# A change to a kernel

A Trainium2 kernel in Tile. Each change is traced through the code before it is run; then its result is given, and at the end why.

## The inputs

From the reference program:

~~~python
D_MODEL = 1024
BATCH = 1
SEQ = 1024
DEPTH = 2
A_WIDTH = 512
A_CONV = 3
B_WIDTH = 512
B_CONV = 31
C_HEADS = 8
C_HEAD_DIM = 64
IDX_HEADS = 8
IDX_DIM = 32
TOPK_MAX = 256
DIFF_HEADS = 4
DIFF_HEAD_DIM = 64
NUM_BUCKETS = 32
MAX_DISTANCE = 128
N_ATTN_HEADS = C_HEADS + DIFF_HEADS
N_GROUPS = 4
EXPERTS_PER_GROUP = 8
N_EXPERTS = N_GROUPS * EXPERTS_PER_GROUP
TOP_E = 2
D_EXPERT = 512
Q_BLOCK = 128
MOE_BLOCK = 128
EPS = 1e-6
N_EVEN = (DEPTH + 1) // 2
N_ODD = DEPTH // 2
AB_SIZES = (A_WIDTH, A_WIDTH, A_WIDTH, B_WIDTH, B_WIDTH)
AB_IN = 3 * A_WIDTH + 2 * B_WIDTH
C_WIDTH = C_HEADS * C_HEAD_DIM
DIFF_QK = DIFF_HEADS * 2 * DIFF_HEAD_DIM
DIFF_V = DIFF_HEADS * 2 * DIFF_HEAD_DIM
CD_SIZES = (C_WIDTH, C_WIDTH, C_WIDTH, IDX_HEADS * IDX_DIM, IDX_DIM, IDX_HEADS, DIFF_QK, DIFF_QK, DIFF_V)
CD_IN = 3 * C_WIDTH + IDX_HEADS * IDX_DIM + IDX_DIM + IDX_HEADS + 2 * DIFF_QK + DIFF_V
kernel_name = 'hybrid_conv_sparse_diff_hmoe_trunk'
~~~

The reference program's inputs, by name, type and shape:

~~~text
x: float32 [1, 1024, 1024]
c: float32 [1, 1024]
positions: int32 [1, 1024]
rel_bias: float32 [32, 12]
norm_g: float32 [2, 2, 1024]
final_norm_g: float32 [1024]
ada_w: float32 [2, 1024, 6144]
ada_b: float32 [2, 6144]
ab_w_in: float32 [1, 1024, 2560]
ab_conv_a: float32 [1, 3, 512]
ab_conv_b: float32 [1, 31, 512]
ab_conv_b_bias: float32 [1, 512]
ab_ln_g: float32 [1, 512]
ab_ln_b: float32 [1, 512]
ab_w_out: float32 [1, 1024, 1024]
cd_w_in: float32 [1, 1024, 3368]
diff_lam: float32 [1, 4, 64]
diff_norm_g: float32 [1, 128]
cd_w_out: float32 [1, 1024, 1024]
moe_wr_g: float32 [2, 1024, 4]
moe_br_g: float32 [2, 4]
moe_wr_e: float32 [2, 1024, 32]
moe_br_e: float32 [2, 32]
moe_w_gate: float32 [2, 32, 1024, 512]
moe_w_up: float32 [2, 32, 1024, 512]
moe_w_down: float32 [2, 32, 512, 1024]
~~~

## The kernel

This version passes the check below. Parts that the changes do not touch are left out, as marked.

~~~python
import math
from contextlib import ExitStack
import numpy as np
import concourse.bass as bass
import concourse.tile as tile
from concourse import mybir
from concourse.bass import ds
F32 = mybir.dt.float32
F32R = mybir.dt.float32r
BF = mybir.dt.bfloat16
I32 = mybir.dt.int32
AF = mybir.ActivationFunctionType
OP = mybir.AluOpType
AX = mybir.AxisListType
PSUM = bass.MemoryType.PSUM
DRAM = bass.MemoryType.DRAM
P = 128
D = 1024
T = 1024
NT = T // P
KT = D // P
DE = 512
NE = 32
# ... lines 24 to 30 stand in the diff
PRE = (9, 0, 0, 1, 1)
FIRST = (2, 1)
NX = 4
SA = lambda nu, i: 1
SB = lambda nu, i: int(i<6)
RS = 1.2977233423563007e-20
def rd(a, off, *dims):
    return bass.AP(tensor=a.tensor, offset=a.offset + off, ap=[list(d) for d in dims])
class Trunk:
    def mark(self, name):
        pass
    def __init__(self, tc, es, ins, out):
# ... lines 43 to 46 left out
        pool = lambda name, bufs, **kw: es.enter_context(tc.tile_pool(name=name, bufs=bufs, **kw))
# ... lines 48 to 50 left out
        self.sm = pool("sm", 2)
# ... lines 52 to 59 left out
    def ps(self, shape=(P, 512), dt=F32, name="ps"):
        return self.psp.tile(list(shape), dt, name=name, tag="ps")
    def ps2(self, name="ps2"):
        return self.psd.tile([P, 2, 512], F32, name=name, tag="ps2")
# ... lines 64 to 67 left out
    def consts(self):
        nc, c = self.nc, self.const
        self.io = io = c.tile([P, P], I32, name="io")
        nc.gpsimd.iota(io, pattern=[[1, P]], base=0, channel_multiplier=-1)
        self.ident = c.tile([P, P], F32, name="ident")
        nc.vector.tensor_scalar(self.ident, io, 0.0, None, op0=OP.is_equal)
        self.ones = c.tile([P, P], F32, name="ones")
        nc.vector.memset(self.ones, 1.0)
        self.iota_e = c.tile([P, NE], F32, name="iota_e")
        nc.gpsimd.iota(self.iota_e, pattern=[[1, NE]], base=0, channel_multiplier=0,
                       allow_small_or_imprecise_dtypes=True)
        self.iota_m = c.tile([P, NE], F32, name="iota_m")
        nc.vector.tensor_scalar(self.iota_m, self.iota_e, -1.0, float(NE - 1), op0=OP.mult, op1=OP.add)
# ... lines 81 to 92 stand in the diff
        self.col_e = self.tokf[:NE, 0:1]
        self.col_m = c.tile([NE, 1], F32, name="col_m")
        nc.vector.tensor_scalar(self.col_m, self.col_e, -1.0, float(NE - 1), op0=OP.mult, op1=OP.add)
        self.capr = c.tile([NE, NE], F32, name="capr")
        r0 = 0
        for r in range(1, NE + 1):
            if r == NE or CAPS[r] != CAPS[r0]:
                nc.vector.memset(self.capr[:, r0:r], float(CAPS[r0]))
                r0 = r
        self.spacer = c.tile([1, 1], F32, name="spacer")
        self.gd = self.dr.tile([4, D], F32, name="gd")
    def rstd_steps(self, dst, ss, n, n_el=D, eps=EPS):
        V = self.nc.vector
# ... lines 106 to 109 left out
        V.tensor_scalar(y.bitcast(I32), v.bitcast(I32), 1, 0x3fffffff, op0=OP.logical_shift_right, op1=OP.bitwise_xor)
        yield 1
        V.tensor_scalar(y, y, RS, None, op0=OP.mult)
# ... lines 113 to 126 left out
    def cond(self):
# ... lines 128 to 130 left out
        nc.scalar.activation(ct, ct, AF.Silu)
# ... lines 132 to 149 left out
    def ada_put(self, l, m, src):
        V = self.nc.vector
# ... lines 152 to 158 left out
        elif m % 3 == 0:
# ... lines 160 to 170 left out
    def ada_steps(self, jobs, ahead=2, direct=False, mid=None):
        nc = self.nc
        steps = [(l, m, h, kh) for l, m in jobs for h in range(2) for kh in range(2)]
        pend, later, turn = {}, {}, None
        def load(n):
            if n >= len(steps):
                return
            l, m, h, kh = steps[n]
# ... lines 179 to 182 left out
        def put(l, m, s, n):
# ... lines 184 to 186 left out
            def rd_():
                t = self.sm.tile([P, 4, KT], F32, name="adr", tag="adr")
                nc.gpsimd.dma_start(t, rd(self.sA, q * 4 * D, (KT, P), (D, 4), (1, KT)))
                def fin():
                    c = self.sm.tile([P, KT], F32, name="adc", tag="adc")
                    nc.vector.tensor_reduce(c, t.rearrange("p r k -> p k r"), axis=AX.X, op=OP.add)
# ... lines 193 to 201 left out
        for n, (l, m, h, kh) in enumerate(steps):
            load(n + ahead)
            wt = pend.pop(n)
# ... lines 205 to 215 left out
            if kh == 1:
                nc.scalar.activation(s[:, h * 512:(h + 1) * 512], pa, AF.Copy)
# ... lines 218 to 221 left out
                elif h == 1:
                    put(l, m, s, n)
            for f in later.pop(n, []):
# ... lines 225 to 228 left out
        for n in range(len(steps), len(steps) + 8):
            for f in later.pop(n, []):
                f()
    def gate_bcast(self, n, lo=0, width=D, part=P, tile_=None, p0=0):
        t = tile_ if tile_ is not None else self.t4([P, width], name="gb")
        self.nc.scalar.dma_start(t[p0:p0 + part], rd(self.gd, n * D + lo, (0, part), (1, width)))
        return t
    def norm_rows(self, xn, x, r):
        self.nc.scalar.activation(xn.rearrange("p (k j) -> p j k", k=KT), x.rearrange("p (j k) -> p j k", k=KT),
                                  AF.Copy, scale=r)
# ... lines 239 to 246 left out
    def moe_begin(self, l):
# ... lines 248 to 257 left out
        nc.gpsimd.memset(ini, float(PAD))
        nc.scalar.dma_start(slots.rearrange("(p b) c -> p (b c)", p=P), ini)
        rt = self.sm.tile([P, 384], F32, name="rt", tag="sc3", bufs=1)
# ... lines 261 to 267 left out
        lt = self.t4([P, D], name="lg")
        self.mo = dict(l=l, rt=rt, after=self.dr.tile([1, 1], F32, name=f"after{l}"), val=val, wr=wr, gr=wt[:2, 512:], br=br, slots=slots, xs=self.dr.tile([T, D], F32, name=f"xs{l}"),
                       xd=self.dr.tile([T, D], F32, name=f"xd{l}"),
                       lg=lt[:, 0:288].rearrange("p (i c) -> p i c", c=36), sl=lt[:2, 512:768].rearrange("p (a b) -> p a b", a=2), scr=self.t4([P, D], name="rscr"), ohs=[], sc=[])
    def moe_fold(self):
        nc, m = self.nc, self.mo
# ... lines 274 to 281 left out
    def moe_pre(self):
        nc, m = self.nc, self.mo
        m["xgs"] = [self.t4([P, D], name="xg") for _ in range(3)]
        for t in m["xgs"]:
            nc.gpsimd.memset(t, 0.0)
    def moe_gate_row(self):
        nc, m = self.nc, self.mo
        nc.scalar.dma_start(m["gr"], rd(self.gd, (2 * m["l"] + 1) * D, (512, 2), (1, 512)))
        for c, w in ((0, 64), (1, 32)):
            s = m["sl"][:, c]
            for p0 in range(0, P, w):
                nc.gpsimd.memset(s[:, p0:p0 + w], float(p0 // w % 2))
            nc.vector.tensor_scalar(s, s, self.tokf[:2, 0:1], None, op0=OP.is_equal)
    def moe_gates(self):
        nc, m = self.nc, self.mo
        t = self.w8([P, 2, D], name="G")
        self.G = t[:, 0]
        self.Gh = t[:, 1].rearrange("p (a b) -> p a b", a=2)
        for c in range(4):
            lhsT = self.ident[:2, c:c + 1].to_broadcast([2, P]) if c < 2 else m["sl"][:, c - 2]
            pg = self.ps()
            nc.tensor.matmul(pg, lhsT=lhsT, rhs=m["gr"], start=True, stop=True)
            nc.scalar.activation(t[:, c // 2, c % 2 * 512:(c % 2 + 1) * 512], pg, AF.Copy)
    def moe_tile_sq(self, i, h):
        m = self.mo
# ... lines 307 to 312 left out
    def moe_tile_r(self, i):
        m = self.mo
        ss = m.pop(("ss", i))
# ... lines 316 to 319 left out
    def moe_tile(self, i):
        m = self.mo
        xn = m.pop(("xn", i))
        self.norm_rows(xn, self.xi(i), m["r", i])
        q = self.nc.scalar if i >= FIRST[0] - 1 else self.nc.sync
        q.dma_start(m["xs"][i * P:(i + 1) * P, :], xn)
        q.dma_start(m["xd"][i * P:(i + 1) * P, 512:], self.xi(i)[:, 512:])
        if i % 2:
            self.xt[i // 2] = None
    def moe_tile_pe(self, i):
        nc, m = self.nc, self.mo
        hT = self.t4([P, KT, P], name="hTt")
        x = self.xi(i)
        for q in range(2):
            pt = self.ps((P, 4, P))
            for k in range(4):
                nc.tensor.transpose(pt[:, k, :], x[:, q * 4 + k::KT], self.ident)
            nc.scalar.activation(hT[:, q * 4:q * 4 + 4, :], pt, AF.Copy)
        m["hT", i] = hT
    def moe_tile_mm(self, i):
        nc, m = self.nc, self.mo
        hT = m.pop(("hT", i))
        pl = m["pl", i] = self.ps((P, 36))
        for k in range(KT):
            nc.tensor.matmul(pl, lhsT=hT[:, k, :], rhs=m["wr"][:, k, :], start=(k == 0), stop=(k == KT - 1))
    def moe_tile_lg(self, i):
        m = self.mo
        self.nc.vector.scalar_tensor_tensor(m["lg"][:, i, :], m.pop(("pl", i)), m["r", i], m["br"],
                                            op0=OP.mult, op1=OP.add)
    def xpose(self, xn, hT, n, a, s):
        nc = self.nc
        for q in range(2):
            pt = self.ps((P, 4, n))
            for k in range(4):
                nc.tensor.transpose(pt[:, k, :], xn[:n, (q * 4 + k) * P:(q * 4 + k + 1) * P], self.ident[:n, :n])
            for k in range(4):
                kk = q * 4 + k
                if q:
                    nc.scalar.activation(hT[:, kk, :n], pt[:, k, :], AF.Identity, bias=s[:, kk:kk + 1],
                                         scale=a[:, kk:kk + 1])
                else:
                    nc.vector.tensor_scalar(hT[:, kk, :n], pt[:, k, :], a[:, kk:kk + 1], s[:, kk:kk + 1],
                                            op0=OP.mult, op1=OP.add)
    def route_steps(self, i0, i1, c0=0):
        nc, tc, m = self.nc, self.tc, self.mo
        V = nc.vector
        n = i1 - i0
        lg = m["lg"][:, i0:i1, :]
# ... lines 368 to 377 left out
        red = lambda o, i_, op: V.tensor_reduce(o, i_, axis=AX.X, op=op)
        bc = lambda t, c: t[:, :, None].to_broadcast([P, n, c])
        lgg, lge = lg[:, :, 0:NG], lg[:, :, NG:]
# ... lines 381 to 408 left out
        V.tensor_tensor(sub, lgg, bc(gm, NG), op=OP.subtract)
# ... lines 410 to 432 left out
        V.tensor_tensor(ohs, roh[0], roh[1], op=OP.add)
        pc = self.ps((P, n, NE))
        mm = [(pc, self.tri[:, 0], ohs)]
        for t0, tl, o in m["ohs"]:
# ... lines 437 to 440 left out
        for k, (o, l_, r_) in enumerate(mm):
            nc.tensor.matmul(o, lhsT=l_, rhs=r_, start=(k == 0), stop=(k == len(mm) - 1))
        m["ohs"].append((i0, n, ohs))
        V.tensor_tensor(m2, m2, m1, op=OP.subtract)
        nc.scalar.activation(sub, sub, AF.Exp)
        nc.scalar.activation(m2, m2, AF.Exp)
        V.tensor_scalar(ev, ev, -1.0, float(NE), op0=OP.mult, op1=OP.add)
# ... lines 448 to 459 left out
        pt = sm(n)
        V.tensor_scalar(m1, m2, 1.0, None, op0=OP.add)
# ... lines 462 to 464 left out
        V.tensor_tensor(pt, pt, m1, op=OP.mult)
# ... lines 466 to 471 left out
        V.scalar_tensor_tensor(di, posk, float(NE), ev, op0=OP.mult, op1=OP.add)
        for k in range(2):
            for j in range(n):
                nc.gpsimd.memset(self.spacer, 0.0)
                st = nc.gpsimd.indirect_dma_start(
                    out=m["slots"], out_offset=bass.IndirectOffsetOnAxis(ap=di[:, k, j:j + 1], axis=0),
                    in_=val[:, j, k, :], in_offset=None)
# ... lines 479 to 481 left out
    def count(self, name):
        nc, m = self.nc, self.mo
        pc = self.ps((P, NE + 1))
        k, last = 0, sum(tl for _, tl, _ in m["ohs"]) - 1
        for _, tl, o in m["ohs"]:
            for j in range(tl):
                nc.tensor.matmul(pc[:, 0:NE], lhsT=self.tri[:, 1], rhs=o[:, j, :], start=(k == 0), stop=(k == last))
                k += 1
        k = 0
        for _, tl, o in m["ohs"]:
            for j in range(tl):
                nc.tensor.matmul(pc[:NE, NE:], lhsT=o[:, j, :], rhs=self.tri[:, 1, 0:1], start=(k == 0), stop=(k == last))
                k += 1
        return pc[:, 0:NE], pc[:NE, NE:]
    def route_first(self):
        nc, m = self.nc, self.mo
        V = nc.vector
        m["tab"] = self.t4([P, D], name="tab")
        t = m["tab"][:, 704:708 + 4 * NE]
        br, bcol, kr = t[:, 0:NE], t[:NE, 4 * NE:4 * NE + 1], t[:, NE:2 * NE]
        mx, fc = t[:, 4 * NE + 1:4 * NE + 3], t[:NE, 4 * NE + 3:4 * NE + 4]
        far = float(1 << 19)
        row, col = self.count("first")
        V.scalar_tensor_tensor(kr, row, float(NE), self.iota_m, op0=OP.mult, op1=OP.add)
        V.scalar_tensor_tensor(fc, col, float(NE), self.col_m, op0=OP.mult, op1=OP.add)
        V.tensor_reduce(mx[:, 0:1], kr, axis=AX.X, op=OP.min)
        V.tensor_scalar(br, kr, mx[:, 0:1], far, op0=OP.is_le, op1=OP.mult)
        V.tensor_tensor(br, br, kr, op=OP.add)
        V.tensor_reduce(mx[:, 1:2], br, axis=AX.X, op=OP.min)
        ef = self.sm.tile([1, 2], I32, name="ef", tag="ef", bufs=1)
# ... lines 512 to 517 left out
        V.tensor_tensor(br, br, kt, op=OP.add)
        V.tensor_scalar(bcol, fc, mx[:NE, 0:1], -far, op0=OP.is_le, op1=OP.mult)
        V.tensor_scalar(fc, fc, mx[:NE, 1:2], -far, op0=OP.is_le, op1=OP.mult)
        V.tensor_tensor(bcol, bcol, fc, op=OP.add)
        V.tensor_tensor(br, br, self.iota_m, op=OP.add)
        V.tensor_tensor(bcol, bcol, self.col_m, op=OP.add)
        m["rf"] = br, bcol, t[:, NE:2 * NE], t[:NE, 3 * NE:4 * NE], fc, mx
        m["ef"] = ef
    def route_heavy(self):
        nc, m = self.nc, self.mo
        V = nc.vector
        br, bcol, kr, R, kc, mx = m["rf"]
        far = float(1 << 19)
        row, col = self.count("heavy")
        V.scalar_tensor_tensor(kr, row, float(NE), br, op0=OP.mult, op1=OP.add)
        V.scalar_tensor_tensor(kc, col, float(NE), bcol, op0=OP.mult, op1=OP.add)
        V.tensor_reduce(mx[:, 0:1], kr, axis=AX.X, op=OP.max)
        eh = self.sm.tile([1, 1], I32, name="eh", tag="eh", bufs=1)
# ... lines 536 to 538 left out
        V.tensor_tensor(br, br, kr, op=OP.add)
        V.tensor_scalar(kc, kc, mx[:NE, 0:1], far, op0=OP.is_ge, op1=OP.mult)
        V.tensor_tensor(bcol, bcol, kc, op=OP.add)
# ... lines 542 to 544 left out
    def route_rank(self):
        nc, m = self.nc, self.mo
        V = nc.vector
        br, bcol, kr, R, kc, mx = m["rf"]
        row, col = self.count("all")
        cc = mx[:NE, 1:2]
        V.scalar_tensor_tensor(kr, row, float(NE), br, op0=OP.mult, op1=OP.add)
        V.scalar_tensor_tensor(kc, col, float(NE), bcol, op0=OP.mult, op1=OP.add)
# ... lines 553 to 556 left out
        pe = self.ps((NE, 2, NE))
        nc.tensor.matmul(pe[:, 0], lhsT=self.col_e.to_broadcast([NE, NE]), rhs=R, start=True, stop=True)
        nc.tensor.matmul(pe[:, 1], lhsT=cc.to_broadcast([NE, NE]), rhs=R, start=True, stop=True)
        eid = self.sm.tile([1, NE], I32, name="eid", tag="eid", bufs=1)
        V.tensor_copy(eid, pe[:1, 0])
        t = m["tab"][:NE, 480:480 + 2 * NE].rearrange("p (a b) -> p a b", b=NE)
        V.tensor_copy(t, pe)
        m["er"] = t
        return eid
    def lists(self):
        nc, m = self.nc, self.mo
        V = nc.vector
# ... lines 569 to 589 stand in the diff
        er = m["er"]
        e, c = er[:, 0], er[:, 1]
        t = m["tab"][:NE, 544:544 + 4 * NE].rearrange("p (a b) -> p a b", b=NE)
        ti = m["tab"][:NE, 672:672 + NE].bitcast(I32)
        nb, inc, ot, st = (t[:, j] for j in range(4))
        V.tensor_tensor(nb, c, self.capr, op=OP.subtract)
        V.tensor_scalar(ti, nb, 0.0, 127.0, op0=OP.max, op1=OP.add)
        V.tensor_scalar(ti, ti, 7, None, op0=OP.arith_shift_right)
        V.tensor_copy(nb, ti)
        V.tensor_tensor_scan(inc, self.ones[:NE, :NE], nb, 0.0, op0=OP.mult, op1=OP.add)
        V.tensor_tensor(nb, inc, nb, op=OP.subtract)
        V.tensor_scalar(ot, nb, self.col_e, None, op0=OP.is_le)
        V.scalar_tensor_tensor(ot, inc, self.col_e, ot, op0=OP.is_gt, op1=OP.mult)
# ... lines 603 to 609 stand in the diff
        yield
        po = self.ps((1, 2, NE))
        for j in range(2):
            nc.tensor.matmul(po[:, j], lhsT=c2[:, j:j + 1], rhs=self.ident[:NE, :NE], start=True, stop=True)
        oe = self.sm.tile([1, 2 * NE + 1], I32, name="oe", tag="oe", bufs=1)
        V.tensor_copy(oe[:, :2 * NE], po.rearrange("p a b -> p (a b)"))
        V.tensor_copy(oe[:, 2 * NE:], inc[:1, NE - 1:NE])
        m["oe"] = oe
    def load_expert(self, l, es):
        ws = [{} for _ in es]
        for _ in self.load_steps(l, es, ws):
            pass
        return ws
    def load_steps(self, l, es, ws):
        nc = self.nc
        G, U, W = (self.i[n] for n in ("moe_w_gate", "moe_w_up", "moe_w_down"))
        for h in range(2):
            for e, wt in zip(es, ws):
                for n, src in (("g", G), ("u", U)):
                    t = self.w8([P, 4, DE], name="w" + n)
                    nc.sync.dma_start(t, src[l, ds(e, 1)].rearrange("o (p k) c -> p (o k) c", p=P)[:, h * 4:h * 4 + 4, :])
                    wt[n, h] = t
                    yield
        for h in range(2):
            for e, wt in zip(es, ws):
                t = self.w8([P, 2, D], name="wd")
                nc.sync.dma_start(t, W[l, ds(e, 1)].rearrange("o (p k) c -> p (o k) c", p=P)[:, h * 2:h * 2 + 2, :])
                wt["d", h] = t
                yield
    def blk_x(self, l, b):
        n = b["n"]
        xT = self.t4([P, KT, P], name="xT")
        self.xpose(b["xg"], xT, n, self.cols["a", l, 1], self.cols["s", l, 1])
        b["xT"] = xT
    def blk_gu(self, b, k0, k1):
# ... lines 645 to 653 stand in the diff
                                     start=(k == 0), stop=(k == KT - 1))
        else:
            c = 64 // len(ws)
            for k in range(k0, k1):
                for j, t in enumerate("gu"):
                    for q, w in enumerate(ws):
                        o = 64 * j + c * q
                        nc.tensor.matmul(pg[o:o + c], lhsT=xT[:, k, c * q:c * q + c], rhs=w[t, k // 4][:, k % 4, :],
                                         start=(k == 0), stop=(k == KT - 1))
    def blk_act(self, b):
        nc = self.nc
        n, pg = b["n"], b.pop("ps")
        hb = self.t4([P, 2, DE], name="hb")
        pv = lambda t: t.rearrange("p (k j) -> p j k", k=4)
        nv = lambda t: t.rearrange("p (j k) -> p j k", k=4)
# ... lines 669 to 674 stand in the diff
        b["hb"] = hb
    def blk_h(self, b):
# ... lines 677 to 682 stand in the diff
            nc.tensor.transpose(pt[:, k, :], hb[p0:p0 + n, 1, k * P:(k + 1) * P], self.ident[p0:p0 + n, p0:p0 + n])
        nc.scalar.activation(hT[:, :, :n], pt, AF.Copy)
        b["hT"] = hT
    def blk_dn(self, b, xd):
# ... lines 687 to 693 stand in the diff
                for h in range(2):
                    nc.tensor.matmul(py[h], lhsT=hT[:, k, :], rhs=ws[0]["d", k // 2][:, k % 2, h * 512:(h + 1) * 512],
                                     start=(k == 0), stop=(k == 3))
            nc.vector.scalar_tensor_tensor(yt.rearrange("p (h c) -> p h c", h=2), p2, b["gate"],
                                           self.G.rearrange("p (h c) -> p h c", h=2), op0=OP.mult, op1=OP.mult)
            m = b["rows"]
            nc.gpsimd.memset(self.spacer, 0.0)
            nc.gpsimd.indirect_dma_start(
                out=xd, out_offset=bass.IndirectOffsetOnAxis(ap=b["a"][0][:m], axis=0), in_=yt[:m], in_offset=None,
                bounds_check=T - 1, oob_is_err=False, compute_op=OP.add)
        else:
            py = self.ps()
            c = 64 // len(ws)
            for k in range(4):
                for h in range(2):
                    for q, w in enumerate(ws):
                        o = c * (h + 2 * q)
                        nc.tensor.matmul(py[o:o + c], lhsT=hT[:, k, c * q:c * q + c],
                                         rhs=w["d", k // 2][:, k % 2, h * 512:(h + 1) * 512],
                                         start=(k == 0), stop=(k == 3))
            nc.vector.scalar_tensor_tensor(yt[:, :512], py, b["gate"], self.Gh[:, len(ws) - 1], op0=OP.mult, op1=OP.mult)
            for q in range(len(ws)):
                ps = slice(2 * c * q, 2 * c * q + 2 * c)
                nc.gpsimd.memset(self.spacer, 0.0)
                nc.gpsimd.indirect_dma_start(
                    out=xd.rearrange("a (h c) -> (a h) c", h=2),
                    out_offset=bass.IndirectOffsetOnAxis(ap=b["a"][q][:2 * c], axis=0), in_=yt[ps, :512], in_offset=None,
                    bounds_check=2 * T - 1, oob_is_err=False, compute_op=OP.add)
    def moe_experts(self, l, eid, tab, xd, ahead):
        nc, tc, m = self.nc, self.tc, self.mo
        xs, xgs = m["xs"], m["xgs"]
        blocks = []
        for item in ORDER:
            r = item[0]
            if len(item) == 2:
                bl = [(4, 64, 64)]
            elif r < 2:
# ... lines 731 to 736 stand in the diff
                bl = [(2, 64, CAPS[r])]
            for j, (c, n, rows) in enumerate(bl):
                blocks.append(dict(item=item, c=c, n=n, rows=rows, first=(j == 0)))
        def reg(eng, r):
# ... lines 741 to 751 stand in the diff
                t = tab[:, b["c"], ds(e, 1), :].rearrange("p o c -> p (o c)")
                nc.gpsimd.tensor_copy(li[:p], t[:p, 0:2])
                nc.gpsimd.tensor_copy(lg[p * q:p * q + p], t[p * q:p * q + p, 2:3])
                b["a"].append(li)
            sts = []
            for q, li in enumerate(b["a"]):
                if q:
                    nc.gpsimd.memset(self.spacer, 0.0)
                sts.append(nc.gpsimd.indirect_dma_start(
                    out=b["xg"][n * q:n * q + n], out_offset=None, in_=xs,
                    in_offset=bass.IndirectOffsetOnAxis(ap=li[:n, 0:1], axis=0),
                    bounds_check=T - 1, oob_is_err=False))
            if len(sts) > 1:
                tc.declare_no_dep(sts[1].ins, sts[0].ins, reason="rows differ")
            b["a"] = [li[:, 1:2] for li in b["a"]]
        self.lists2(tab)
        gather(blocks[0], 0)
        gather(blocks[1], 1)
        self.moe_gates()
# ... lines 771 to 776 stand in the diff
            xgs.append(self.t4([P, D], name="xg"))
            nc.gpsimd.memset(xgs[-1], 0.0)
        self.blk_x(l, blocks[0])
        prev = None
        cur = None
        for k, b in enumerate(blocks):
            if b["first"]:
                it = b["item"]
                if it == ORDER[0]:
                    cur = m["w0"]
                    for _ in m["ld0"]:
                        pass
                elif it == ORDER[1]:
# ... lines 790 to 792 left out
                else:
                    cur = self.load_expert(l, [reg(nc.sync, r) for r in it])
            b["w"] = cur
            if k == 0:
                for j in range(3, NX):
                    gather(blocks[j], j)
            if k + NX < len(blocks):
                gather(blocks[k + NX], k)
# ... lines 801 to 804 left out
            if prev is not None:
                self.blk_dn(prev, xd)
# ... lines 807 to 817 left out
        nc.sync.dma_start(m["after"], prev["hb"][127:128, 1, 0:1])
        res = ahead()
        self.blk_h(prev)
        self.blk_dn(prev, xd)
# ... lines 822 to 825 left out
        with tc.For_i(0, n, 1) as j:
            e = nc.sync.value_load(oe[0:1, ds(j, 1)], min_val=0, max_val=NE - 1)
            s0 = nc.sync.value_load(oe[0:1, ds(j + NE, 1)], min_val=0, max_val=T)
            lf = self.sm.tile([P, 3], F32, name="lf", tag="lf", bufs=1)
            nc.sync.dma_start(lf, sv[ds(s0, P), ds(e, 1), :].rearrange("p o c -> p (o c)"))
            lc = self.sm.tile([P, 2], I32, name="lc", tag="lc", bufs=1)
            nc.vector.tensor_copy(lc, lf[:, 0:2])
            b = dict(item=(0,), n=P, rows=P, gate=lf[:, 2:3], a=[lc[:, 1:2]])
            b["xg"] = xgs[0]
            nc.gpsimd.indirect_dma_start(
                out=xgs[0], out_offset=None, in_=xs,
                in_offset=bass.IndirectOffsetOnAxis(ap=lc[:, 0:1], axis=0),
                bounds_check=T - 1, oob_is_err=False)
# ... lines 839 to 843 left out
            self.blk_dn(b, xd)
        return res
    def moe_first(self):
        nc, m = self.nc, self.mo
# ... lines 848 to 852 left out
    def moe(self, ahead):
        m = self.mo
# ... lines 855 to 863 left out
        tab = self.lists()
        if 1:
            self.nc.sync.dma_start(m["after"], tab[0:1, 0, 0, 0:1])
            load(PRE[3], "ld0", "ld1")
        self.mark("moe exp")
        xd = m["xd"]
        res = self.moe_experts(l, eid, tab, xd, ahead)
        self.mo = None
        self.mark("combine")
        return xd, res
    def split(self, raw, hi, lo, heavy=False):
        nc = self.nc
        nc.scalar.activation(hi, raw, AF.Copy)
        (nc.gpsimd if heavy else nc.vector).tensor_tensor(lo, raw, hi.bitcast(F32), op=OP.subtract)
# ... lines 878 to 882 left out
    def load_w(self, src, off, pitch, rows, width):
        t = self.w8([P, rows, width], name="wraw")
        self.nc.sync.dma_start(t, rd(src, off, (rows * pitch, P), (pitch, rows), (1, width)))
        return t
    def split_w(self, t, rows, width):
        hi = self.w8([P, rows, width], F32R, name="whi")
        lo = self.w8([P, rows, width], F32R, name="wlo")
        self.split(t, hi, lo)
        return hi, lo
    def make_hT(self, l, half, hi, lo, on_pool=(), on_dve=()):
        nc = self.nc
        a, s = self.cols["a", l, 0], self.cols["s", l, 0]
        h = half
        ts = {}
        def parts(k):
            t = ts.pop(k, None)
            if t is None:
                return
            oh, ol = hi[k // 2][:, k % 2, h * 512:(h + 1) * 512], lo[k // 2][:, k % 2, h * 512:(h + 1) * 512]
            if k in on_pool:
                nc.gpsimd.tensor_scalar(oh, t, 1.0, 0.0, op0=OP.mult, op1=OP.add)
            else:
                nc.scalar.activation(oh, t, AF.Copy)
            nc.vector.tensor_tensor(ol, t, oh.bitcast(F32), op=OP.subtract)
        for k in range(KT):
            pt = self.ps((P, 4, P))
            for q in range(4):
                nc.tensor.transpose(pt[:, q, :], self.xi(4 * h + q)[:, k::KT], self.ident)
# ... lines 911 to 924 left out
    def conv_mixer(self):
        nc = self.nc
        V, A, PE = nc.vector, nc.scalar, nc.tensor
        W = self.i["ab_w_in"]
# ... lines 929 to 933 left out
        def load(n):
            if n < len(order):
                nm, p = order[n]
                if nm == "gv":
                    t = raws[n] = self.w8([P, 8, 256], name="wraw")
                    for j, c0 in enumerate((col["glu"], col["val"])):
# ... lines 940 to 955 left out
        for h in range(2):
            for k in range(KT):
                pt = self.ps((P, 4, P))
                for q in range(4):
                    PE.transpose(pt[:, q, :], self.xi(4 * h + q)[:, k::KT], self.ident)
                pf = pt.rearrange("p q t -> p (q t)")
                o = xnT[k // 2][:, k % 2, h * 512:(h + 1) * 512]
                if k % 2:
                    A.activation(o, pf, AF.Copy)
# ... lines 965 to 967 left out
        pv = self.ps((P, 2, P))
        PE.transpose(pv[:, 0, :124], vec[:124, 0], self.ident[:124, :124])
        PE.transpose(pv[:, 1, :24], vec[:24, 1], self.ident[:24, :24])
        V.tensor_copy(self.c0[:, 384:508], pv[:, 0, :124])
        V.tensor_copy(self.c0[:, 508:532], pv[:, 1, :24])
        self.xt = None
        for n, _ in enumerate(first):
            if n == 6:
                nxt = self.split_w(raws.pop(0), 8, 256)
        self.mark("d0 hT")
# ... lines 978 to 997 left out
        cb, lg, lb = (self.c0[:, 520 + 4 * j:524 + 4 * j] for j in range(3))
# ... lines 999 to 1009 left out
        def lnorm(h):
            hs = slice(h * 512, (h + 1) * 512)
            p2 = self.ps2()
            pm, pvr = p2[:, 0], p2[:, 1]
# ... lines 1014 to 1042 left out
            for b in range(4):
                V.tensor_tensor(u[b][:, hs], u[b][:, hs], rr, op=OP.mult)
                A.activation(u[b][:, hs], u[b][:, hs], AF.Silu, bias=lb[:, b:b + 1], scale=lg[:, b:b + 1])
                yield 0.7
        def drain(t):
            while fill and t > 0:
                d = next(fill[0], None)
                if d is None:
                    fill.pop(0)
# ... lines 1052 to 1054 left out
        for n, (nm, p) in enumerate(order):
# ... lines 1056 to 1062 left out
            for j in range(4):
# ... lines 1064 to 1069 left out
                if True:
# ... lines 1071 to 1085 left out
                    elif nm == "gv":
# ... lines 1087 to 1148 left out
    def out_begin(self, W, small=False):
        ws = self.ows = {}
        todo = [(1, 0), (1, 1), (0, 0), (0, 1)]
        raw = [self.out_raw(W, 0, *todo[0])]
        for n, (q, r) in enumerate(todo):
# ... lines 1154 to 1156 left out
            if small and q:
                hi, lo = self.t4([P, 2, 512], F32R, name="whi4"), self.t4([P, 2, 512], F32R, name="wlo4")
                rs = slice(0, 2)
            else:
                if r == 0:
                    hi, lo = self.w8([P, 4, 512], F32R, name="whi"), self.w8([P, 4, 512], F32R, name="wlo")
# ... lines 1163 to 1165 left out
    def out_proj(self, ys, W, gate):
        nc, V = self.nc, self.nc.vector
        ws = self.ows
        def prep(h, q):
            hi = lo = None
            for r in range(2):
                t = self.out_raw(W, h, q, r)
                if h and q:
                    hi, lo = self.t4([P, 2, 512], F32R, name="whi4"), self.t4([P, 2, 512], F32R, name="wlo4")
                    ws[h, 2 * q + r] = hi, lo
                    self.split(t, hi, lo, heavy=True)
                else:
                    if r == 0:
                        hi, lo = self.w8([P, 4, 512], F32R, name="whi"), self.w8([P, 4, 512], F32R, name="wlo")
# ... lines 1180 to 1182 left out
        def steps(n):
# ... lines 1184 to 1261 left out
        last = self.route_steps(i, NT, 400)
# ... lines 1263 to 1266 left out
        nc, V = self.nc, self.nc.vector
# ... lines 1268 to 1278 left out
        V.tensor_scalar(self.lam, self.lam, self.lam0, None, op0=OP.add)
# ... lines 1280 to 1287 left out
    def attn_any(self, ys, xd):
        nc, tc = self.nc, self.tc
        V, A, PE = nc.vector, nc.scalar, nc.tensor
        W = self.i["cd_w_in"]
# ... lines 1292 to 1295 left out
        hT = [self.w8([P, 2, T], name="ahT") for _ in range(4)]
# ... lines 1297 to 1338 left out
        with tc.For_i(0, T, P) as j0:
# ... lines 1340 to 1343 left out
            pq = col("pq", I32)
# ... lines 1345 to 1407 left out
            def softmax(r, q0, k0, bias, mask):
# ... lines 1409 to 1412 left out
                L = t4("L")
# ... lines 1414 to 1433 left out
            def pv(L, c0, n):
                vt = self.t4([P, NT, n], name="vt")
                nc.sync.dma_start(vt, tV.rearrange("(i p) c -> p i c", p=P)[:, :, c0:c0 + n])
                po = self.ps()
                for g in range(2):
                    pt = self.ps((P, 4, P))
                    for k in range(4):
                        PE.transpose(pt[:, k, :], L[:, (4 * g + k) * P:(4 * g + k + 1) * P], self.ident)
                    lt = self.t4([P, 4, P], name="lt")
                    V.tensor_copy(lt, pt)
                    for k in range(4):
                        PE.matmul(po[:, :n], lhsT=lt[:, k, :], rhs=vt[:, 4 * g + k, :], start=(g + k == 0),
                                  stop=(g == 1 and k == 3))
                return po
            r1, r2 = col("r1"), col("r2")
            for h in range(8):
                L = softmax(r1, 64 * h, 512 + 64 * h, bias_of(h), mC)
# ... lines 1451 to 1484 left out
    def near_table(self):
# ... lines 1486 to 1489 left out
        last = self.sm.tile([12, 1], F32, name="rbl", tag="rbl", bufs=1)
# ... lines 1491 to 1509 left out
    def qk_proj(self, hhi, hlo, jobs, store):
        nc = self.nc
        V, A = nc.vector, nc.scalar
# ... lines 1513 to 1565 left out
    def idx_proj(self, hhi, hlo, raw):
        nc = self.nc
        V, A, G = nc.vector, nc.scalar, nc.gpsimd
        def prep(t, n):
            hi, lo = self.t4([P, KT, n], F32R, name="wih"), self.t4([P, KT, n], F32R, name="wil")
# ... lines 1571 to 1594 left out
        for lo_, n in ((512, 512), (256, 256)):
            for c in range(2):
                pp = group(w[1 + c], P, lo_, n)
                if pw is None:
# ... lines 1599 to 1602 left out
                    ws = self.sm.tile([P, NT, 8], F32, name="wsg", tag="wsg", bufs=1)
# ... lines 1604 to 1617 left out
    def v_proj(self, hhi, hlo, vd, ws):
# ... lines 1619 to 1626 left out
        def prep(q):
            hi, lo = self.w8([P, KT, 256], F32R, name="whi"), self.w8([P, KT, 256], F32R, name="wlo")
# ... lines 1629 to 1654 left out
    def score_steps(self, QI, KI, wa, ws, sc):
        nc = self.nc
        V, A, G = nc.vector, nc.scalar, nc.gpsimd
# ... lines 1658 to 1682 left out
    def select_steps(self, sc, mC, flag):
        nc = self.nc
        V, A = nc.vector, nc.scalar
# ... lines 1686 to 1688 left out
        sm = lambda name, n=6, dt=F32: self.sm.tile([P, n], dt, name="z" + name, tag="z" + name, bufs=1)
# ... lines 1690 to 1701 left out
        pos, zer, lo, hi, t = sm("pos"), sm("zer"), sm("lo"), sm("hi"), sm("t")
        V.tensor_scalar(pos, cg, 256.0, None, op0=OP.is_ge)
        V.tensor_scalar(zer, c0, 256.0, None, op0=OP.is_ge)
        V.tensor_tensor(zer, zer, pos, op=OP.subtract)
        V.tensor_scalar(hi, hi0, 1.0001, 1.0e-30, op0=OP.mult, op1=OP.add)
        V.tensor_tensor(hi, hi, pos, op=OP.mult)
        V.tensor_scalar(t, pos, -1.0, 1.0, op0=OP.mult, op1=OP.add)
        V.tensor_tensor(lo, lo0, t, op=OP.mult)
        V.scalar_tensor_tensor(lo, pos, 1.0e-30, lo, op0=OP.mult, op1=OP.add)
        S = 11
# ... lines 1712 to 1752 left out
        V.tensor_tensor(o8, o8, m8, op=OP.mult)
        V.tensor_reduce(t, o8, axis=AX.X, op=OP.add)
        nz = sm("nz")
        V.tensor_scalar(nz, zer, -1.0, 1.0, op0=OP.mult, op1=OP.add)
        V.tensor_tensor(t, t, nz, op=OP.mult)
        V.tensor_tensor(o8, m8, b3(t), op=OP.is_gt)
        V.tensor_reduce(g, o8, axis=AX.X, op=OP.add)
        need = sm("need")
        V.tensor_scalar(ch, ch, 1.0, None, op0=OP.add)
        V.tensor_tensor(need, ch, g, op=OP.subtract)
        V.tensor_tensor(need, need, nz, op=OP.mult)
        V.tensor_scalar(cg, cg, -1.0, 256.0, op0=OP.mult, op1=OP.add)
        V.tensor_tensor(cg, cg, zer, op=OP.mult)
        V.tensor_tensor(need, need, cg, op=OP.add)
# ... lines 1767 to 1782 left out
        V.tensor_scalar(vs, vs, 256.0, None, op0=OP.not_equal)
        V.tensor_reduce(flag, vs, axis=AX.X, op=OP.add)
    def attn_fast(self, vd, yT, mC, store, gen, sel, flag):
        nc = self.nc
        V, A, PE, G = nc.vector, nc.scalar, nc.tensor, nc.gpsimd
# ... lines 1788 to 1817 left out
        def expo(u, m):
# ... lines 1819 to 1823 left out
            tab = d["near"][:, m if kind == "c" else 0, 256 - nw:]
            if kind == "c" and i >= 2:
                tab = cbs[i][m]
# ... lines 1827 to 1900 left out
        def put(r, y, t):
            hi, lo = t.bitcast(F32R), y.bitcast(F32R)
# ... lines 1903 to 1952 left out
        def collect():
            for _ in gen:
                pass
            pq = self.ps()
# ... lines 1957 to 1985 left out
        for u in units + [None, None, None]:
# ... lines 1987 to 2019 left out
            p1, p2 = u, p1
# ... lines 2021 to 2023 left out
    def attn_consts(self):
        nc = self.nc
        V = nc.vector
# ... lines 2027 to 2032 left out
        lam, self.ntab = self.lam_consts(), self.near_table()
# ... lines 2034 to 2045 left out
        V.tensor_scalar(pf, pf, 0.0, None, op0=OP.not_equal)
        last = self.last
        V.tensor_scalar(last, self.tokf[:, 0:1], float(P - 1), None, op0=OP.not_equal)
        V.tensor_tensor(pf[:, 7:8], pf[:, 7:8], last, op=OP.mult)
        V.tensor_reduce(self.steps, pf, axis=AX.X, op=OP.add)
        self.cmask = self.const.tile([P, P], F32, name="cmask")
        V.tensor_scalar(self.cmask, self.io, 0.0, -3.0e38, op0=OP.is_gt, op1=OP.mult)
    def attn_ahead(self):
        ws = []
# ... lines 2055 to 2059 left out
    def attn_layer(self, xd, ws):
        nc, tc = self.nc, self.tc
        V, A = nc.vector, nc.scalar
# ... lines 2063 to 2155 left out
    def build(self):
# ... lines 2157 to 2165 left out
        xd, fg = self.moe(final_ahead)
# ... lines 2167 to 2169 left out
        of = {i: (g, j) for g, t in enumerate(groups) for j, i in enumerate(t)}
# ... lines 2171 to 2231 left out
~~~

## The check

Each version is built for the chip and then run in the instruction-level simulator with its race detector on. The run must end, and the outputs must be finite and agree with the reference within bounds. A version can fail by a data race, a semaphore race, a deadlock, NaN or inf, wrong values, a read of memory that it has not written, or a refusal by the build. The simulator fills memory that was never written with NaN and refuses most reads of bytes that still belong to an earlier tile. Tile gives a tile its slot at its first write; tiles of one tag take their slots in the order in which the code first writes them, while other ready work may be reordered; a deadlock over slots is found when the kernel is built. The race detector takes semaphore waits and drains, with what follows from them, as order. Queue order serves between TensorE's matmuls and transposes, except in the row-tile case below; on another engine it does not order a compute instruction's write after an earlier compute instruction's read, whatever the distance. It also counts as data races, when nothing orders them, two engines on one PSUM bank and 32-partition quadrant, reads included; two matmuls from different row tiles of one tiling mode into one bank and quadrant; and two Pool instructions in which different Q7 cores both read or both write the same 16 partitions, the cores being counted from each operand's start partition. A wait on an engine's compute instruction covers its earlier compute instructions. Most reads of SBUF or PSUM bytes last written under another tensor's name are refused, padding included.

## Change 1, to the kernel above

~~~diff
--- before.py
+++ after.py
@@ -24,7 +24,7 @@
 NG = 4
 EG = 8
 EPS = 1e-6
-CAPS = [256] * 2 + [192] * 3 + [128] * 3 + [120, 112, 104, 96, 96, 80, 80] + [64] * 11 + [32] * 6
+CAPS = [256] * 2 + [192] * 3 + [128] * 3 + [96] * 7 + [64] * 11 + [32] * 6
 ORDER = [(30, 31), (0,), (15,), (7,), (20,), (21,), (14,), (4,), (24,), (16,), (12,), (22,), (2,), (8,), (6,), (19,), (25,), (9,), (3,), (28, 29), (1,), (11,), (10,), (23,), (5,), (13,), (17,), (26, 27), (18,)]
 NOV = 24
 PAD = 1 << 20
@@ -81,12 +81,13 @@
         self.desc = c.tile([P, NE], F32, name="desc")
         nc.vector.tensor_scalar(self.desc, self.iota_e, -1.0, float(NE), op0=OP.mult, op1=OP.add)
         self.misc = c.tile([P, 8], F32, name="misc")
-        self.half, self.half2, self.dng, self.lam, self.lamn, self.last, self.steps = (
-            self.misc[:, k:k + 1] for k in range(7))
+        self.half, self.half2, self.dng, self.lam, self.lamn, self.last, self.steps, self.quart = (
+            self.misc[:, k:k + 1] for k in range(8))
         nc.vector.memset(self.half[:64], 0.0)
         nc.vector.memset(self.half[64:], 1.0)
         for q in range(4):
             nc.vector.memset(self.half2[32 * q:32 * q + 32], float(q % 2))
+            nc.vector.memset(self.quart[32 * q:32 * q + 32], float(q))
         self.tokf = c.tile([P, NT], F32, name="tokf")
         nc.gpsimd.iota(self.tokf, pattern=[[P, NT]], base=0, channel_multiplier=1,
                        allow_small_or_imprecise_dtypes=True)
@@ -569,21 +570,31 @@
         tab = m["tab"][:, 0:480].rearrange("p (b e c) -> p b e c", b=5, c=3)
         tv = tab.rearrange("p b e c -> p b (e c)")
         nc.scalar.dma_start(tv[:, 0:2], m["slots"].rearrange("(b p e) c -> p b (e c)", p=P, e=NE)[:, 0:2])
-        pt = self.ps((P, 3, 3 * NE))
+        pt = self.ps((P, 4, 3 * NE))
         for b in range(2):
             for h in range(2):
                 nc.tensor.matmul(pt[64 * h:64 * h + 64, b], lhsT=self.ident[:, 0:64], rhs=tv[:, b], start=True, stop=True)
         for h in range(4):
             nc.tensor.matmul(pt[32 * h:32 * h + 32, 2], lhsT=self.ident[:, 0:32], rhs=tv[:, 0], start=True, stop=True)
+            nc.tensor.matmul(pt[32 * h:32 * h + 32, 3], lhsT=self.ident[:, 64:96], rhs=tv[:, 0], start=True, stop=True)
         m["pt"] = pt
         return tab
     def lists2(self, tab):
         m = self.mo
         V = self.nc.vector
         pt = m["pt"].rearrange("p b (e c) -> p b e c", c=3)
-        V.tensor_copy(tab[:, 2:], pt)
+        V.tensor_copy(tab[:, 2:], pt[:, :3])
         V.tensor_scalar(tab[:, 2:4, :, 1], pt[:, :2, :, 1], 2.0, self.half, op0=OP.mult, op1=OP.add)
         V.tensor_scalar(tab[:, 4, :, 1], pt[:, 2, :, 1], 2.0, self.half2, op0=OP.mult, op1=OP.add)
+    def lists3(self, tab):
+        m, V = self.mo, self.nc.vector
+        pt = m.pop("pt").rearrange("p b (e c) -> p b e c", c=3)
+        t = m["t5"] = m["tab"][:, 704:704 + 2 * NE].rearrange("p (e c) -> p e c", c=2)
+        V.tensor_scalar(t[:, :, 0], pt[:, 3, :, 1], 4.0, self.quart, op0=OP.mult, op1=OP.add)
+        V.tensor_copy(t[:, :, 1], pt[:, 3, :, 2])
+        self.Gq = m["tab"][:, 768:]
+        for q in range(4):
+            self.gate_bcast(2 * m["l"] + 1, lo=256 * q, width=256, part=32, tile_=self.Gq, p0=32 * q)
     def overflow(self):
         nc, m = self.nc, self.mo
         V = nc.vector
@@ -603,7 +614,7 @@
         V.scalar_tensor_tensor(st, nb, -128.0, self.capr, op0=OP.mult, op1=OP.add)
         V.tensor_tensor(st, st, ot, op=OP.mult)
         V.tensor_tensor(e, e, ot, op=OP.mult)
-        c2 = m["tab"][:NE, 704:706]
+        c2 = nb[:, 0:2]
         V.tensor_reduce(c2[:, 0:1], e, axis=AX.X, op=OP.add)
         V.tensor_reduce(c2[:, 1:2], st, axis=AX.X, op=OP.add)
         V.scalar_tensor_tensor(c2[:, 1:2], self.col_e, 128.0, c2[:, 1:2], op0=OP.mult, op1=OP.add)
@@ -645,9 +656,23 @@
         nc = self.nc
         n, ws, xT = b["n"], b["w"], b["xT"]
         if k0 == 0:
-            b["ps"] = self.ps2() if n == P else self.ps()
+            b["ps"] = self.ps2() if n > 64 else self.ps()
         pg = b["ps"]
-        if n == P:
+        if n == 96:
+            w = ws[0]
+            for k in range(k0, k1):
+                for j, t in enumerate("gu"):
+                    nc.tensor.matmul(pg[64 * j:64 * j + 64, 0], lhsT=xT[:, k, :64], rhs=w[t, k // 4][:, k % 4, :],
+                                     start=(k == 0), stop=(k == KT - 1))
+            if k1 % 4 == 0:
+                for k in range(k1 - 4, k1):
+                    for j, t in enumerate("gu"):
+                        r = w[t, k // 4][:, k % 4, :].rearrange("p (c k) -> p k c", k=4)
+                        for a in (0, 1):
+                            o = 64 * (1 - j) + 32 * a
+                            nc.tensor.matmul(pg[o:o + 32, 1, :256], lhsT=xT[:, k, 64:96], rhs=r[:, 2 * a:2 * a + 2],
+                                             start=(k == 0), stop=(k == KT - 1))
+        elif n == P:
             for k in range(k0, k1):
                 for j, t in enumerate("gu"):
                     nc.tensor.matmul(pg[:, j], lhsT=xT[:, k, :], rhs=ws[0][t, k // 4][:, k % 4, :],
@@ -669,6 +694,11 @@
         if n == P:
             nc.scalar.activation(hb[:, 0, :], pg[:, 0], AF.Silu)
             nc.vector.tensor_tensor(pv(hb[:, 1, :]), nv(hb[:, 0, :]), nv(pg[:, 1]), op=OP.mult)
+        elif n == 96:
+            nc.scalar.activation(hb[64:, 0, :], pg[:64, 0], AF.Silu)
+            nc.vector.tensor_tensor(pv(hb[64:, 1, :]), nv(hb[64:, 0, :]), nv(pg[64:, 0]), op=OP.mult)
+            nc.scalar.activation(hb[:64, 0, :256], pg[64:, 1, :256], AF.Silu)
+            nc.vector.tensor_tensor(hb[:64, 1, :256], hb[:64, 0, :256], pg[:64, 1, :256], op=OP.mult)
         else:
             nc.scalar.activation(hb[64:, 0, :], pg[:64], AF.Silu)
             nc.vector.tensor_tensor(pv(hb[64:, 1, :]), nv(hb[64:, 0, :]), nv(pg[64:]), op=OP.mult)
@@ -677,6 +707,16 @@
         nc = self.nc
         n, hb = b["n"], b["hb"]
         hT = self.t4([P, 4, P], name="hT")
+        if n == 96:
+            pt, pq = self.ps((P, 4, 64)), self.ps((P, 2, 64))
+            for k in range(4):
+                nc.tensor.transpose(pt[:, k, :], hb[64:, 1, k * P:(k + 1) * P], self.ident[64:, 64:])
+            for k in range(2):
+                nc.tensor.transpose(pq[:, k, :], hb[:64, 1, k * P:(k + 1) * P], self.ident[:64, :64])
+            b["hT"] = hT.rearrange("p a b -> p (a b)")[:, :384].rearrange("p (a b) -> p a b", b=64)
+            nc.scalar.activation(b["hT"][:, :4], pt, AF.Copy)
+            nc.vector.tensor_copy(b["hT"][:, 4:], pq)
+            return
         pt = self.ps((P, 4, n))
         p0 = 0 if n == P else 64
         for k in range(4):
@@ -687,7 +727,27 @@
         nc, tc = self.nc, self.tc
         n, ws, hT = b["n"], b["w"], b["hT"]
         yt = self.t4([P, D], name="yt")
-        if n == P:
+        if n == 96:
+            p2, w = self.ps2(), ws[0]
+            for k in range(4):
+                for h in range(2):
+                    nc.tensor.matmul(p2[64 * h:64 * h + 64, 0], lhsT=hT[:, k, :],
+                                     rhs=w["d", k // 2][:, k % 2, h * 512:(h + 1) * 512], start=(k == 0), stop=(k == 3))
+            for k in range(4):
+                for q in range(4):
+                    nc.tensor.matmul(p2[32 * q:32 * q + 32, 1, :256],
+                                     lhsT=hT[:, 4 + k % 2, 32 * (k // 2):32 * (k // 2) + 32],
+                                     rhs=w["d", k // 2][:, k % 2, q * 256:(q + 1) * 256], start=(k == 0), stop=(k == 3))
+            g = b["gate"]
+            for j, (c, G) in enumerate(((512, self.Gh[:, 0]), (256, self.Gq))):
+                y = yt[:, 512 * j:512 * j + c]
+                nc.vector.scalar_tensor_tensor(y, p2[:, j, :c], g[:, j:j + 1], G, op0=OP.mult, op1=OP.mult)
+                nc.gpsimd.memset(self.spacer, 0.0)
+                nc.gpsimd.indirect_dma_start(
+                    out=xd.rearrange("a (h c) -> (a h) c", c=c),
+                    out_offset=bass.IndirectOffsetOnAxis(ap=b["a"][j], axis=0), in_=y, in_offset=None,
+                    bounds_check=D // c * T - 1, oob_is_err=False, compute_op=OP.add)
+        elif n == P:
             p2 = self.ps2()
             py = [p2[:, 0], p2[:, 1]]
             for k in range(4):
@@ -731,6 +791,8 @@
                 bl = [(0, P, P), (1, P, P)]
             elif CAPS[r] > P:
                 bl = [(0, P, P), (3, 64, CAPS[r] - P)]
+            elif CAPS[r] == 96:
+                bl = [(5, 96, 96)]
             elif CAPS[r] > 64:
                 bl = [(0, P, CAPS[r])]
             else:
@@ -741,11 +803,27 @@
             return eng.value_load(eid[0:1, r:r + 1], min_val=0, max_val=NE - 1)
         def gather(b, k):
             it = b["item"]
-            lg = b["gate"] = self.sm.tile([P, 1], F32, name="lgt", tag="lgt", bufs=NX + 2)
+            lg = b["gate"] = self.sm.tile([P, 2], F32, name="lgt", tag="lgt", bufs=NX + 2)
             b["xg"] = xgs[k % NX]
             b["a"] = []
             n, p = (b["rows"], P) if len(it) == 1 else (32, 64)
             lt = self.sm.tile([P, 2, 2], I32, name="li", tag="li", bufs=NX + 3)
+            if n == 96:
+                e = ds(reg(nc.gpsimd, it[0]), 1)
+                t0, t2, t5 = (t[:, e, :].rearrange("p o c -> p (o c)") for t in (tab[:, 0], tab[:, 2], m["t5"]))
+                li = lt.rearrange("p a b -> p (a b)")
+                nc.gpsimd.tensor_copy(li[:, 0:1], t0[:, 0:1])
+                nc.gpsimd.tensor_copy(li[:, 1:2], t2[:, 1:2])
+                nc.gpsimd.tensor_copy(li[:, 2:3], t5[:, 0:1])
+                nc.gpsimd.tensor_copy(lg[:, 0:1], t2[:, 2:3])
+                nc.gpsimd.tensor_copy(lg[:, 1:2], t5[:, 1:2])
+                nc.gpsimd.indirect_dma_start(
+                    out=b["xg"][:n], out_offset=None, in_=xs,
+                    in_offset=bass.IndirectOffsetOnAxis(ap=li[:n, 0:1], axis=0),
+                    bounds_check=T - 1, oob_is_err=False)
+                b["a"] = [li[:, 1:2], li[:, 2:3]]
+                return
+            b["gate"] = lg = lg[:, 0:1]
             for q, r in enumerate(it):
                 li = lt[:, q]
                 e = reg(nc.gpsimd, r)
@@ -771,6 +849,7 @@
         if PRE[4]:
             nc.sync.dma_start(m["after"], xgs[0][0:1, 0:1])
         gather(blocks[2], 2)
+        self.lists3(tab)
         for n in ("wr", "lg", "sl", "gr", "scr"):
             m.pop(n)
         while len(xgs) < NX:
~~~

### Trace

1. Hunks in order.
- CAPS: ranks 8 to 14 become 96; blocks `(5, 96, 96)`.
- consts: `quart` is `misc` column 7, value q on quadrant q.
- lists/lists2/lists3: `pt` is (P,4,96); new `t5` = `tab[:,704:768]`, `Gq` = `tab[:,768:1024]`.
- overflow: `c2` moves to `nb[:, 0:2]`.
- blk_gu/blk_act/blk_h/blk_dn: n == 96 branches with `ps2`, `pt`, `pq`, two scatters.
- gather: `lgt` is [P,2]; five Pool copies; `lists3` is called after gather 2.

2. lists. `pt` is 4·96·4 = 1536 B, inside one bank. Every matmul has start and stop, K = 128, so nothing accumulates and there is one row tile. `ident[:, 64:96]` puts slot rows 64..95 on each quadrant of plane 3. `t5[:,:,0]` = 4·token + q is a row of the `c=256` view; for PAD it is 4·2^20 + q, exact in fp32 and above the bound 4·1024−1 = 4095, provided column 1 holds the token, as the `2.0` line of lists2 assumes.

3. Does holding `pt` longer starve tag "ps"? Between lists2 and lists3 `moe_gates` takes four `pg` tiles, each released by its ScalarE copy. `m["pt"]` already lived across the gap from lists to lists2; with two or more slots this rotates. The pool sizes are left out. lists3 precedes `blk_x`, and its VectorE reads wait on nothing later.

4. Do `t5` and `Gq` overwrite live data in `tab`? route_first uses columns 704..835: `br` 704..735, `kr` 736..767, `R` 800..831, `bcol` 832, `mx` 833..834, `fc` 835. Their printed readers end in route_rank, which yields `eid` before moe_experts; the DMA into `Gq` is a later write to the same tile, which Tile orders. overflow uses `er` 480..543, `t` 544..671, `ti` 672..703, none touched. The old `c2` at 704:706 would have hit `t5`; the new one is `nb[:, 0:2]`, whose last read is `scalar_tensor_tensor(st, nb, -128.0, ...)`, before the first reduce into `c2`. `inc`, read afterwards, is t[:,1], a separate range. `gd` row 2l+1 is the row moe_gate_row already loads.

5. Are ranks and overflow consistent? `capr` is built from CAPS runs, so 96 flows in; tokens past 96 go to overflow blocks starting at the cap. Capacity shrinks by 24+16+8 = 48 and grows by 32. Whether NOV = 24 still bounds the loop count is in lines left out.

6. gather. ORDER begins (30,31), (0,) twice, (15,), (7,), (20,), (21,), (14,): the first 96 block is k = 7, gathered at k = 3, after lists3 set `m["t5"]`. All five Pool copies run over partitions 0..127 with both operands starting at 0, so each core keeps its own 16 partitions. `li` columns 0,1,2 and `lg` columns 0,1 are written and only those are read. Rows 96..127 of `xg` are not read: `xn[:n]`.

7. blk_gu, n = 96. `xT[:, k, :96]` is written by xpose. Bank 0: g on partitions 0..63, u on 64..127, separate quadrants, start at k = 0. Bank 1: j=0 gives o = 64, 96; j=1 gives o = 0, 32: four groups, one per quadrant. The Trainium skill, PSUM — Partial Sum Buffer, says groups in different quadrants of a bank are independent, and the two banks do not share bits. With calls (0,4),(4,8) or steps of 1 or 2, `range(k1-4, k1)` covers 0..3 and 4..7. A single (0,8) call would skip k = 0..3; the call lines are left out. `r[:, 2a:2a+2]` streams columns 4c+k for k = 2a, 2a+1, 256 outputs in (k, c) order.

8. blk_act. Main part equals the 64 path. Tail: Silu of `pg[64:,1,:256]` lands in `hb[:64,0,:256]`, times `pg[:64,1,:256]`: partitions 0..31 pair g(a=0) with u(a=0), 32..63 a=1. One PSUM input only. Can ScalarE and VectorE meet on a bank and quadrant? Bank 0: ScalarE reads quadrants 0,1, VectorE 2,3; bank 1 the reverse. No pair coincides, and each VectorE op waits on its Silu through `hb`. `hb[127,1,0]`, read for `after`, is written by the main part; the last block is rank 18 anyway.

9. blk_h. Transposes from partitions 64.. go to `pt`, those from 0..63 to `pq`: different row tiles, two live tiles, two banks. `pq[c, kk, 32a+t]` is hidden unit 4c + 2a + kk for token 64+t. `hT` view (6,64): planes 0..3 by ScalarE, 4..5 by VectorE, all 384 columns written. Could a later tile reusing a bank meet the other row tile? A reuse waits on the release by the evacuating copy, which waits on the transposes.

10. blk_dn. Tail `lhsT = hT[:, 4 + k%2, 32*(k//2):...]`: k=0 (kk0,a0), k=1 (kk1,a0), k=2 (kk0,a1), k=3 (kk1,a1), so unit 4c+k, matching `w["d", k//2][:, k%2]` from `(p k)` rows. Quadrant q holds output columns 256q.. for tokens 64..95, matching `Gq` quarter q and index 4·token+q. `yt` columns 0..511 and 512..767 are written before their scatters; `p2[:,1,:256]` is fully written.

11. The two scatters. Both accumulate into `xd`, tokens of slots 0..63 and 64..95 of one expert, so indices are unique in each DMA. Are they ordered? The Trainium skill, DMA: Bandwidth & Descriptors, warns that a shared queue gives no order and an accumulate needs the earlier DMA's semaphore. Both write the pool tile `xd`, no `declare_no_dep` is added, so Tile keeps the write-after-write wait. The view 1024·4 rows × 256 equals the tensor size.

12. `ps2` pressure. Ranks 8..14 took `ps2` in both blk_gu and blk_dn before as n = P blocks, and still take one each. blk_h takes two "ps" tiles at once instead of one, both released by copies that depend only on the transposes; a preceding 64 block's `py` is released by its own VectorE op. SBUF growth is a few bytes in `lgt`.

13. Operand legality. Matmul outputs start at 0/32/64/96 with M = 32 or 64; the strided fp32 `rhs` keeps dim 0 as the partition. `scalar_tensor_tensor` has PSUM in0, SBUF `G` and scalar at partition 0. Memsets on `quart` start on quadrant edges like `half2`, and `misc` has 8 columns.

14. No printed line leads to a fault. The riskiest new accesses are the different-row-tile transposes, closed by `pt, pq = self.ps(...), self.ps(...)`, and the reuse of `tab` 704..1023, closed by `c2 = nb[:, 0:2]`. Residual risk lies in unprinted slot counts (deadlock) and the blk_gu call ranges (values). The version should pass.

Verdict before the run: it passes the check (chance of passing: 72 in 100).

### Result

The version passed the check. It also gave the right result on a Trainium2 chip.

## Why change 1 passed

A near version failed with a data race:

~~~text
PsumBankConflict: PSUM bank conflict (core 0): PE WRITE(ps_4493) and the earlier PE WRITE(ps_4493) both use PSUM bank 3, partitions 0-31, and nothing orders them: the earlier instruction is PE instruction #2248 and engine PE is only synchronized with PE instructions through #2240. PSUM collision: two Tensor Engine matmuls from different row tiles (stationary operands at SBUF partitions 64 and 0, tiling mode 64x128) write the same PSUM bank quadrant (partitions 0-127 and 0-127) without ordering. The PE array runs different row tiles of one tiling mode concurrently; on trn2 this is NRT error 1004 (PSUM_COLLISION) at 4 or more fp32 columns per matmul and silently wrong sums at 1-2 columns.
[cut]
~~~

From that version to this one:

~~~diff
--- before.py
+++ after.py
@@ -709,11 +709,12 @@
         hT = self.t4([P, 4, P], name="hT")
         if n == 96:
-            pt = self.ps((P, 6, 64))
+            pt, pq = self.ps((P, 4, 64)), self.ps((P, 2, 64))
             for k in range(4):
                 nc.tensor.transpose(pt[:, k, :], hb[64:, 1, k * P:(k + 1) * P], self.ident[64:, 64:])
             for k in range(2):
-                nc.tensor.transpose(pt[:, 4 + k, :], hb[:64, 1, k * P:(k + 1) * P], self.ident[:64, :64])
+                nc.tensor.transpose(pq[:, k, :], hb[:64, 1, k * P:(k + 1) * P], self.ident[:64, :64])
             b["hT"] = hT.rearrange("p a b -> p (a b)")[:, :384].rearrange("p (a b) -> p a b", b=64)
-            nc.scalar.activation(b["hT"], pt, AF.Copy)
+            nc.scalar.activation(b["hT"][:, :4], pt, AF.Copy)
+            nc.vector.tensor_copy(b["hT"][:, 4:], pq)
             return
         pt = self.ps((P, 4, n))
~~~

The most fragile place is the `n == 96` branch of `blk_h`. It transposes `hb[64:, 1, ...]` four times and `hb[:64, 1, ...]` twice: operands starting at SBUF partitions 64 and 0, so two row tiles of one tiling mode, each writing PSUM partitions 0-127.

The near version put all six in `pt = self.ps((P, 6, 64))`, 6·64·4 = 1536 B, one bank. The message reports two PE writes to `ps_4493` in bank 3, "stationary operands at SBUF partitions 64 and 0, tiling mode 64x128", with #2248 not covered by a wait; these are likely the `pt[:, k, :]` and `pt[:, 4 + k, :]` transposes, the message naming no lines.

The rule comes from the message and from the Trainium skill, PSUM — Partial Sum Buffer: different row tiles may not access one bank at the same time, and software must synchronize them. Queue order does not do so. The two agree, including error 1004.

`pt, pq = self.ps((P, 4, 64)), self.ps((P, 2, 64))` keeps it right: two live tiles, two banks. The evacuation follows the split, ScalarE reading `pt` and VectorE `pq`, so the two readers also sit on different banks. The older path is safe with one tile because all its transposes share one `p0`.

The trace in hindsight. Step 9 decided it: partition-64 transposes go to `pt`, partition-0 ones to `pq`, the very split that the near version lacked.

Steps 2 (column 1 holding the token), 3 (pool sizes), 4 (readers of `tab` in left-out lines, such as those of `route_heavy`), 5 (`NOV`), 7 (`blk_gu` call ranges) and 12 (slot counts) rested on left-out lines. The result settles the slot counts, since the build found no deadlock, and the call ranges and column meaning, since the values agree. `NOV` is settled for these inputs alone; other routings are not run.

To carry over. When a change adds matmuls or transposes whose operands start at a different SBUF partition (64 against 0) in the same tiling mode as their neighbours, check that each group writes its own PSUM tile, even where all outputs would fit in one bank.
